# A change to a kernel

A Trainium2 kernel in raw Bass. Each change is traced through the code before it is run; then its result is given, and at the end why.

## The inputs

From the reference program:

~~~python
D_MODEL = 1024
BATCH = 1
SEQ = 256
DEPTH = 1
ATTN_GROUPS = ((128, 1), (512, 4), (2048, 16))
N_ATTN_GROUPS = len(ATTN_GROUPS)
ATTN_HEADS = 8
ATTN_HEAD_DIM = D_MODEL // 16
ATTN_GROUP_WIDTH = ATTN_HEADS * ATTN_HEAD_DIM
ATTN_QKV_WIDTH = N_ATTN_GROUPS * ATTN_GROUP_WIDTH
RET_HEADS = 4
RET_KEY_DIM = D_MODEL // 8
RET_VALUE_DIM = 2 * RET_KEY_DIM
RET_QK_WIDTH = RET_HEADS * RET_KEY_DIM
RET_V_WIDTH = RET_HEADS * RET_VALUE_DIM
RET_CHUNK = 128
N_BRANCHES = 2
IN_SPLITS = (ATTN_QKV_WIDTH, ATTN_QKV_WIDTH, ATTN_QKV_WIDTH,
             RET_QK_WIDTH, RET_QK_WIDTH, RET_V_WIDTH, RET_V_WIDTH,
             D_MODEL, D_MODEL)
IN_WIDTH = sum(IN_SPLITS)
N_EXPERT_GROUPS = 4
EXPERTS_PER_GROUP = 8
N_EXPERTS = N_EXPERT_GROUPS * EXPERTS_PER_GROUP
TOP_K_IN_GROUP = 2
EXPERT_FF = D_MODEL // 2
EPS = 1e-6
kernel_name = "hybrid_dilated_attn_retention_hmoe_block"
_drawn_inputs = setup_inputs
def setup_inputs(seed: int = 0) -> dict:
    key = jax.random.key(seed)
    ks = jax.random.split(key, 16)
    f32 = jnp.float32
    nrm = lambda k, shape, fan_in: jax.random.normal(k, shape, f32) * (fan_in ** -0.5)
    gain = lambda k, shape: 1.0 + 0.01 * jax.random.normal(k, shape, f32)
    return {
        "x": jax.random.normal(ks[0], (BATCH, SEQ, D_MODEL), f32),
        "g_mix": gain(ks[1], (DEPTH, D_MODEL)),
        "w_in": nrm(ks[2], (DEPTH, D_MODEL, IN_WIDTH), D_MODEL),
        "w_attn_branch": nrm(ks[3], (DEPTH, ATTN_GROUP_WIDTH, D_MODEL), ATTN_GROUP_WIDTH),
        "w_ret_branch": nrm(ks[4], (DEPTH, RET_V_WIDTH, D_MODEL), RET_V_WIDTH),
        "w_out": nrm(ks[5], (DEPTH, D_MODEL, D_MODEL), D_MODEL),
        "g_ffn": gain(ks[6], (DEPTH, D_MODEL)),
        "w_group_router": nrm(ks[7], (DEPTH, D_MODEL, N_EXPERT_GROUPS), D_MODEL),
        "b_group_router": 0.01 * jax.random.normal(ks[8], (DEPTH, N_EXPERT_GROUPS), f32),
        "w_expert_router": nrm(ks[9], (DEPTH, D_MODEL, N_EXPERTS), D_MODEL),
        "b_expert_router": 0.01 * jax.random.normal(ks[10], (DEPTH, N_EXPERTS), f32),
        "w_gate": nrm(ks[11], (DEPTH, N_EXPERTS, D_MODEL, EXPERT_FF), D_MODEL),
        "w_up": nrm(ks[12], (DEPTH, N_EXPERTS, D_MODEL, EXPERT_FF), D_MODEL),
        "w_down": nrm(ks[13], (DEPTH, N_EXPERTS, EXPERT_FF, D_MODEL), EXPERT_FF),
        "g_final": gain(ks[14], (D_MODEL,)),
    }
def setup_inputs(seed=0):
    import zlib
    import numpy as np
    out = dict(_drawn_inputs(seed))
    spreads = {}
    factors = {'b_group_router': 3.907, 'b_expert_router': 8.0, 'g_final': 33.124, 'g_ffn': 3.133}
    for name, (base, spread) in spreads.items():
        noise = np.random.default_rng([zlib.crc32(name.encode()), seed]).standard_normal(out[name].shape)
        drawn = base * np.exp(spread * noise) if base else spread * noise
        out[name] = __import__('jax').numpy.asarray(drawn.astype(out[name].dtype))
    for name, factor in factors.items():
        out[name] = (out[name] * factor).astype(out[name].dtype)
    return out
~~~

## The kernel

This version passes the check below. Parts that the changes do not touch are left out, as marked.

~~~python
from contextlib import ExitStack
import numpy as np
import concourse.bass as bass
from concourse import mybir
ALU = mybir.AluOpType
ACT = mybir.ActivationFunctionType
AX_X = mybir.AxisListType.X
F32 = mybir.dt.float32
F32R = mybir.dt.float32r
I32 = mybir.dt.int32
P = 128
GROUPS = ((128, 1), (512, 4), (2048, 16))
HEADS = 8
HEAD_DIM = 64
RET_HEADS = 4
N_GROUPS = 4
PER_GROUP = 8
EPS = 1e-6
SLOTS = 64
MASKED = -1e30
RING = 6
def chain(eng, sem, base):
    count = [0]
    def link(ins):
        count[0] += 1
        ins.then_inc(sem, 1)
        eng.wait_ge(sem, base + count[0])
    return link, count
def hybrid_block(nc, x, g_mix, w_in, w_attn, w_ret, w_out, g_ffn, w_router, b_router,
                 w_gate, w_up, w_down, g_final, out):
    T, D = x.shape
    TT = T // P
    KT = D // P
    NG = len(GROUPS)
    AW = HEADS * HEAD_DIM
    RK = D // 8
    RV = 2 * RK
    E, _, FF = w_gate.shape
    FT = FF // P
    NP = E // 2
    PAIRS = HEADS // 2
    NR = N_GROUPS + E
    ROUNDS = T // SLOTS
    CYCLE = 5
    CH = 4
    SLOT_N = 10
    HALF = D // 2
    assert NP % CYCLE == 1 and 6 * CYCLE % SLOT_N == 0
    assert TT == 2 and KT == 8 and RK == P and HALF == 512 and FT * P == 512 and E == N_GROUPS * PER_GROUP
    COL_Q, COL_K, COL_V = 0, NG * AW, 2 * NG * AW
    COL_RQ = 3 * NG * AW
    COL_RK = COL_RQ + RET_HEADS * RK
    COL_RV = COL_RK + RET_HEADS * RK
    COL_RG = COL_RV + RET_HEADS * RV
    COL_GA = COL_RG + RET_HEADS * RV
    COL_GR = COL_GA + D
# ... lines 57 to 59 left out
    wout_v = w_out.rearrange("(c p) n -> p c n", p=P)
    wg_v = w_gate.rearrange("e (p k) f -> e p (k f)", k=KT)
    wu_v = w_up.rearrange("e (p k) f -> e p (k f)", k=KT)
    wd_v = w_down.rearrange("e (c p) d -> e p c d", p=P)
    attn_v = [w_in_v[:, :, c:c + NG * AW].rearrange("p k (g n) -> p k g n", g=NG) for c in (COL_Q, COL_K, COL_V)]
    qk_v = w_in_v[:, :, COL_RQ:COL_RV].rearrange("p k (h n) -> p k h n", h=2)
# ... lines 66 to 68 left out
    with ExitStack() as ctx:
        def sb(name, shape, dt=F32):
            return ctx.enter_context(nc.sbuf_tensor(name, shape, dt))
        def sem(name):
            return ctx.enter_context(nc.semaphore(name))
        ps = ctx.enter_context(nc.psum_tensor("ps", [P, 8, 512], F32))
        RAW = 1024
# ... lines 76 to 88 left out
        before = sb("before", [P, P])
# ... lines 90 to 106 left out
        UC = [NG * T, NG * P]
        work = sb("work", [P, 4 * (UC[0] + UC[1])])
        def carve(at):
            def take(n):
                at[0] += n
                return work[:, at[0] - n:at[0]]
            return take
# ... lines 114 to 134 left out
        take = carve([0])
        xg = take(KT * P).rearrange("p (k s) -> p k s", k=KT)
        sg = take(FF)
        hid = take(FF)
        hidT = take(FT * P).rearrange("p (f s) -> p f s", f=FT)
        take = carve([D + KT * T])
        yS = take(D)
        take = carve([2 * D + FF])
        onehot = take(TT * P).rearrange("p (a s) -> p a s", a=TT)
        gated = take(TT * P).rearrange("p (a s) -> p a s", a=TT)
# ... lines 145 to 155 left out
        br = sb("br", [P, NR])
        lg = sb("lg", [P, TT, NR])
        ra = sb("ra", [P, TT, NR])
        rb = sb("rb", [P, TT, NR])
        r1 = sb("r1", [P, 12, TT])
        oh1 = sb("oh1", [P, TT, E])
        oh2 = sb("oh2", [P, TT, E])
        gate = sb("gate", [P, TT, E])
        sel = sb("sel", [P, TT, E])
        sel_all = sb("sel_all", [P, E])
        pos = sb("pos", [P, TT, E])
        fuller = sb("fuller", [NP, 1])
        begun = sb("begun", [NP, ROUNDS])
        rounds = sb("rounds", [NP, 1])
        sched = sb("sched", [1, 2, NP], I32)
        gatedT = sb("gatedT", [P, T])
        res = hn[:, :, :, :].rearrange("p a k q -> p a (k q)")
        s_x = [sem(f"s_x{t}") for t in range(TT)]
        s_gain = sem("s_gain")
        s_wr = sem("s_wr")
        raw_loaded = [sem(f"raw_loaded{s}") for s in range(CH)]
        hi_ready, lo_ready, chunk_used = sem("hi_ready"), sem("lo_ready"), sem("chunk_used")
        slot_loaded = [sem(f"slot_loaded{i}") for i in range(SLOT_N)]
        early = sem("early")
        second_up, second_down = sem("second_up"), sem("second_down")
        s_out = sem("s_out")
        const_ready = sem("const_ready")
        pool_chain = sem("pool_chain")
        dve_chain = sem("dve_chain")
        sq_done = sem("sq_done")
        ms_done = sem("ms_done")
        rstd_done = sem("rstd_done")
        hn_done = sem("hn_done")
        hT_psum = sem("hT_psum")
        hT_act = sem("hT_act")
        hT_dve = sem("hT_dve")
        zeros_ready = sem("zeros_ready")
        age_done = sem("age_done")
        decay_done = sem("decay_done")
        aq_ev, ak_ev, av_ev = sem("aq_ev"), sem("ak_ev"), sem("av_ev")
        as_done, as_chain, as_ready = sem("as_done"), sem("as_chain"), sem("as_ready")
        slope_chain = sem("slope_chain")
        ap_ready = sem("ap_ready")
        apt_done, apt_act, apt_dve = sem("apt_done"), sem("apt_act"), sem("apt_dve")
        ap_rden, ap_norm = sem("ap_rden"), sem("ap_norm")
        aoT_done, aoT_hi, aoT_lo = sem("aoT_done"), sem("aoT_hi"), sem("aoT_lo")
        rqk_ev, rv_ev = sem("rqk_ev"), sem("rv_ev")
        rat_done, rat_ev = sem("rat_done"), sem("rat_ev")
# ... lines 204 to 218 left out
        xg_act, xg_dve = sem("xg_act"), sem("xg_dve")
        gate_half = sem("gate_half")
        gate_done, up_done, silu_done, hid_ready = sem("gate_done"), sem("up_done"), sem("silu_done"), sem("hid_ready")
        hidT_done, hidT_ev = sem("hidT_done"), sem("hidT_ev")
        pgt_done, pgt_ev = sem("pgt_done"), sem("pgt_ev")
        down_done = [sem(f"down_done{h}") for h in range(2)]
        yS_ev = [sem(f"yS_ev{h}") for h in range(2)]
        stream_done = sem("stream_done")
        fin = sem("fin")
        GI = D // 256
        Q_RET = 3 * PAIRS
        Q_GATE = Q_RET + 3 * RET_HEADS
        Q_ATTN = Q_GATE + GI
        Q_WRET = Q_ATTN + PAIRS // CH
        Q_OUT = Q_WRET + 2 * RET_HEADS // CH
        QUADS = Q_OUT + KT // CH
        W_A, W_R, W_G, W_B = 2 * NG * P, 2 * RV, 2 * 512, D
        def raw(s, n):
            return ring[:, 0, s * RAW:s * RAW + n]
        def parts(s, n, steps):
            return [split[:, s, a, 0:n].rearrange("p (k n) -> p k n", k=steps) for a in range(2)]
        slots = [ring[:, s, :] for s in range(6)] + [oRT_slot[:, :], mid[:, :], store[:, :], hT_slot[:, :]]
        def tiles_of(m):
            return [(6 * m + j) % SLOT_N for j in range(6)]
        def loads_of(m, j):
            return sum((2 if b >= 4 else 1) * (tiles_of(a)[b] == tiles_of(m)[j]) for a in range(m + 1) for b in range(6))
        def bank(b, n=512):
            return ps[:, b, 0:n]
        def banks(b, n=1024):
            return ps[:, b:b + 2, :].rearrange("p b n -> p (b n)")[:, 0:n]
        def s_cols(u):
            return (banks(4, UC[0]), bank(6, UC[1]), banks(2, UC[0]), bank(7, UC[1]))[u]
        block = ctx.enter_context(nc.Block())
        @block.sync
        def _(sp):
            for t in range(TT):
                sp.dma_start(xs[:, t, :], x_v[:, t, :]).then_inc(s_x[t], 16)
            sp.dma_start(gain[:, :], g_mix.partition_broadcast(P)).then_inc(s_gain, 16)
            def load_quad(Q, piece):
                for s in range(CH):
                    if not isinstance(Q, int) or Q > 0:
                        sp.wait_ge(lo_ready, CH * Q + s + 1 - CH)
                    for m in range(2):
                        sp.dma_start(*piece(s, m)).then_inc(raw_loaded[s], 16)
            def columns_of(view, n_parts, width, i):
                def piece(s, m):
                    dst = raw(s, 2 * n_parts * width).rearrange("p (k g n) -> p k g n", k=2, g=n_parts)
                    return dst[:, m], view[:, 2 * s + m, :, bass.ds(i * width, width)]
                return piece
            def plain_columns(col, width, i):
                def piece(s, m):
                    dst = raw(s, 2 * width).rearrange("p (k n) -> p k n", k=2)
                    return dst[:, m], w_in_v[:, 2 * s + m, bass.ds(col + i * width, width)]
                return piece
            def full_rows(view, c):
                def piece(s, m):
                    return raw(s, D)[:, m * HALF:(m + 1) * HALF], view[:, c + s, m * HALF:(m + 1) * HALF]
                return piece
            def load_pair(i):
                for m in range(3):
                    load_quad(3 * i + m, columns_of(attn_v[m], NG, P, i))
            load_pair(0)
            with sp.Fori(1, PAIRS) as i:
                load_pair(i)
            def quarter(slot, src, i):
                sp.dma_start(ring[:, slot, bass.ds(i * 1024, 1024)], src).then_inc(early, 16)
            with sp.Fori(0, RET_HEADS) as i:
                load_quad(Q_RET + 3 * i, columns_of(qk_v, 2, RK, i))
                quarter(3, wu_v[1][:, bass.ds(i * 1024, 1024)], i)
                load_quad(Q_RET + 1 + 3 * i, plain_columns(COL_RV, RV, i))
                quarter(4, wd_v[0][:, bass.ds(i, 1), :].rearrange("p c n -> p (c n)"), i)
                load_quad(Q_RET + 2 + 3 * i, plain_columns(COL_RG, RV, i))
                quarter(5, wd_v[1][:, bass.ds(i, 1), :].rearrange("p c n -> p (c n)"), i)
            for s in (3, 4, 5):
                sp.sem_inc(slot_loaded[s], 16 if s == 3 else 32)
            with sp.Fori(0, GI) as i:
                load_quad(Q_GATE + i, columns_of(gates_v, 2, 256, i))
            for Q, view, c in ((Q_ATTN, wattn_v, 0), (Q_WRET, wret_v, 0), (Q_WRET + 1, wret_v, CH),
                               (Q_OUT, wout_v, 0), (Q_OUT + 1, wout_v, CH)):
                load_quad(Q, full_rows(view, c))
            sp.wait_ge(hn_done, TT)
            sp.dma_start(gain[:, :], g_ffn.partition_broadcast(P)).then_inc(s_gain, 16)
            def load_tile(p, m, j):
                slot = tiles_of(m)[j]
                view = (wg_v, wu_v, wd_v)[j // 2]
                src = view[2 * p + j % 2] if isinstance(p, int) else view[bass.ds(2 * p + j % 2, 1)]
                dst = slots[slot]
                if not isinstance(p, int):
                    src = src.rearrange("e p n -> (e p) n")
                sp.dma_start(dst, src).then_inc(slot_loaded[slot], 16)
            sp.wait_ge(chunk_used, CH * (Q_WRET + 2))
            load_tile(1, 1, 0)
            sp.wait_ge(b_ready, KT // 2)
            load_tile(1, 1, 1)
            sp.wait_ge(lo_ready, CH * QUADS)
            load_tile(0, 0, 0)
            sp.wait_ge(chunk_used, CH * QUADS)
            load_tile(0, 0, 1)
            load_tile(0, 0, 2)
            load_tile(1, 1, 2)
            load_tile(1, 1, 3)
            sp.wait_ge(hn_done, 2 * TT)
            sp.dma_start(gain[:, :], g_final.partition_broadcast(P)).then_inc(s_gain, 16)
            sp.wait_ge(sched_ready, 1)
            def rounds_before(p):
                return sp.value_load(sched[0:1, 1, bass.ds(p, 1) if not isinstance(p, int) else slice(p, p + 1)],
                                     min_val=1, max_val=ROUNDS * NP)
            def load_experts(p, m, first=0, halves=False):
                if first == 0:
                    before_last = rounds_before(p - 1)
                    sp.wait_ge(up_done, before_last)
                    load_tile(p, m, 0)
                    load_tile(p, m, 1)
                    sp.wait_ge(down_done[1], before_last)
                    if halves:
                        for h in range(2):
                            for j in (2, 3):
                                slot, words = tiles_of(m)[j], slice(h * 2048, (h + 1) * 2048)
                                sp.dma_start(slots[slot][:, words], wu_v[2 * p + j % 2][:, words]).then_inc(
                                    second_up if h else slot_loaded[slot], 16)
                    else:
                        load_tile(p, m, 2)
                        load_tile(p, m, 3)
                last = rounds_before(p)
                for a, read in ((0, gate_half), (1, gate_done)):
                    sp.wait_ge(read, last)
                    for j in (4, 5):
                        slot, e = tiles_of(m)[j], 2 * p + j % 2
                        steps, cols = slice(2 * a, 2 * a + 2), slice(0, HALF if halves else D)
                        src = wd_v[e] if isinstance(p, int) else wd_v[bass.ds(e, 1)].rearrange("e p c n -> (e p) c n")
                        sp.dma_start(slots[slot].rearrange("p (c n) -> p c n", c=FT)[:, steps, cols],
                                     src[:, steps, cols]).then_inc(slot_loaded[slot], 16)
                if halves:
                    for j in (4, 5):
                        sp.dma_start(slots[tiles_of(m)[j]].rearrange("p (c n) -> p c n", c=FT)[:, :, HALF:],
                                     wd_v[2 * p + j % 2][:, :, HALF:]).then_inc(second_down, 16)
            load_experts(1, 1, first=4)
            for m in range(2, CYCLE):
                load_experts(m, m)
            with sp.Fori(1, NP // CYCLE) as i:
                for m in range(CYCLE):
                    load_experts(CYCLE * i + m, m)
            load_experts(NP - 1, 0, halves=True)
            for t in range(TT):
                for h in range(2):
                    sp.wait_ge(fin, 2 * t + h + 1)
                    cols = slice(h * HALF, (h + 1) * HALF)
                    sp.dma_start(out_v[:, t, cols], res[:, t, cols]).then_inc(s_out, 16)
            sp.wait_ge(s_out, 16 * TT * 2)
        @block.gpsimd
        def _(pool):
            link, _n = chain(pool, pool_chain, 0)
            link(pool.memset(ident[:, :], 0.0))
            pool.affine_select(out=ident[:, :], in_=ident[:, :], compare_op=ALU.not_equal, fill=1.0, base=0,
                               pattern=[[-1, P]], channel_multiplier=1).then_inc(const_ready, 1)
            pool.memset(half_neg[:, :], -0.5).then_inc(const_ready, 1)
            def inv_root(n):
                for t in range(TT):
                    pool.wait_ge(ms_done, TT * n + t + 1)
                    pool.tensor_tensor(out=rstd[:, n, t:t + 1], in0=ms[:, n, t:t + 1], in1=half_neg[:, 0:1],
                                       op=ALU.pow).then_inc(rstd_done, 1)
# ... lines 380 to 401 left out
        def _(act):
            act.dma_start(wr[:, :, :], w_router.rearrange("(p k) n -> p k n", k=KT)).then_inc(s_wr, 16)
            act.dma_start(br[:, :], b_router.partition_broadcast(P)).then_inc(s_wr, 16)
            def high(Q, s, n):
                act.wait_ge(raw_loaded[s], 32 * Q + 32)
                if not isinstance(Q, int) or Q > 0:
                    act.wait_ge(chunk_used, CH * Q + s + 1 - CH)
                act.activation(split[:, s, 0, 0:n], raw(s, n), ACT.Copy).then_inc(hi_ready, 1)
# ... lines 410 to 414 left out
            def transposed_high(t):
                for h in range(2):
                    b = 2 * t + h
                    act.wait_ge(hT_psum, b + 1)
                    act.activation(hT[:, 0, 4 * h:4 * h + 4, t * P:(t + 1) * P],
                                   ps[:, b, :].rearrange("p (k t) -> p k t", k=4), ACT.Copy).then_inc(hT_act, 1)
# ... lines 421 to 430 left out
            def attention(i, n_next):
# ... lines 432 to 434 left out
                for j in range(2):
                    rows_j = slice(j * HEAD_DIM, (j + 1) * HEAD_DIM)
                    act.activation(qT[rows_j, j].rearrange("p g t -> p (g t)"), banks(0, NG * T)[rows_j], ACT.Copy,
                                   scale=float(HEAD_DIM) ** -0.5).then_inc(aq_ev, 1)
# ... lines 439 to 451 left out
                act.wait_ge(aoT_done, i + 1)
                at = slice(i, i + 1) if isinstance(i, int) else bass.ds(i, 1)
                act.activation(oAT[:, 0, at, :].rearrange("p a t -> p (a t)"), bank(4, T), ACT.Copy).then_inc(aoT_hi, 1)
            with act.Fori(0, PAIRS - 1) as i:
# ... lines 456 to 477 left out
            for q in range(GI):
                for s in range(CH):
                    high(Q_GATE + 1 + q, s, W_G if q < GI - 1 else W_B)
                act.wait_ge(chunk_used, CH * (Q_GATE + 1 + q))
                for a, dst in ((0, gateA), (1, gateR)):
# ... lines 483 to 495 left out
            def squares(n):
                for t in range(TT):
                    act.wait_ge(sq_done, TT * n + t)
                    if n == 1 and t == TT - 1:
                        act.wait_ge(chunk_used, CH * QUADS)
                    else:
                        act.wait_ge(stream_done, (TT - 1) * (n - 1) + t + 1)
                    act.activation(junk, banks(4 + 2 * t), ACT.Square, accum_out=ss[:, n, t:t + 1]).then_inc(sq_done, 1)
# ... lines 504 to 515 left out
            with act.Fori(0, NP) as p:
                R = act.value_load(sched[0:1, 0, bass.ds(p, 1)], min_val=1, max_val=ROUNDS)
                C = act.value_load(sched[0:1, 1, bass.ds(p, 1)], min_val=0, max_val=ROUNDS * NP)
                with act.Fori(0, R) as r:
                    n = C + r
                    act.wait_ge(gather_lo, n + 1)
                    act.activation(xg[:, 0:4, :].rearrange("p k s -> p (k s)"), bank(0), ACT.Copy).then_inc(xg_act, 1)
                    act.wait_ge(gate_done, n + 1)
                    act.activation(sg, bank(2), ACT.Silu).then_inc(silu_done, 1)
                    act.wait_ge(hidT_done, n + 1)
                    act.activation(hidT.rearrange("p f s -> p (f s)"), bank(0), ACT.Copy).then_inc(hidT_ev, 1)
                    for h in range(2):
                        act.wait_ge(down_done[h], n + 1)
                        act.activation(yS[:, h * HALF:(h + 1) * HALF], bank(2 + h), ACT.Copy).then_inc(yS_ev[h], 1)
            squares(2)
        @block.vector
        def _(dve):
            link, _n = chain(dve, dve_chain, 0)
            def low(Q, s, n):
                dve.wait_ge(hi_ready, CH * Q + s + 1)
                dve.tensor_tensor(split[:, s, 1, 0:n], raw(s, n), split[:, s, 0, 0:n].bitcast(F32),
                                  ALU.subtract).then_inc(lo_ready, 1)
            def mean_square(n):
                for t in range(TT):
                    dve.wait_ge(sq_done, TT * n + t + 1)
                    dve.tensor_scalar(ms[:, n, t:t + 1], ss[:, n, t:t + 1], 1.0 / D, EPS, ALU.mult,
                                      ALU.add).then_inc(ms_done, 1)
            def permuted(ap):
                return ap.rearrange("q (p k) -> q k p", k=KT)
            for j in range(2):
                link(dve.memset(slope[:, j:j + 1], 2.0 ** (-8.0 * (j + 1) / HEADS)))
            for j in range(2):
                dve.memset(qT[(1 - j) * HEAD_DIM:(2 - j) * HEAD_DIM, j], 0.0).then_inc(zeros_ready, 1)
            dve.sem_inc(aoT_lo, 1)
            dve.sem_inc(roT_lo, 1)
            mean_square(0)
            dve.wait_ge(s_gain, 16)
# ... lines 553 to 556 left out
            def transposed_low(t):
                for h in range(2):
                    b = 2 * t + h
                    dve.wait_ge(hT_act, b + 1)
                    steps, tokens = slice(4 * h, 4 * h + 4), slice(t * P, (t + 1) * P)
                    dve.tensor_tensor(hT[:, 1, steps, tokens], ps[:, b, :].rearrange("p (k t) -> p k t", k=4),
                                      hT[:, 0, steps, tokens].bitcast(F32), ALU.subtract).then_inc(hT_dve, 1)
            low(0, 0, W_A)
            low(0, 1, W_A)
# ... lines 566 to 581 left out
            def attention(i, n_next):
# ... lines 583 to 589 left out
                def normalise(u):
                    dve.wait_ge(ap_ready, 4 * i + u + 1)
                    dve.reciprocal(rden[:, u:u + 1], den[:, u:u + 1]).then_inc(ap_rden, 1)
                    dve.wait_ge(ap_rden, 4 * i + u + 1)
                    dve.tensor_scalar(probs[u], probs[u], rden[:, u:u + 1], None, ALU.mult).then_inc(ap_norm, 1)
                for u in range(4):
                    span = T if u % 2 == 0 else P
                    dve.wait_ge(as_done, 4 * i + u + 1)
                    dve.scalar_tensor_tensor(probs[u].rearrange("p (g s) -> p g s", g=NG),
# ... lines 599 to 605 left out
                for u in range(1, 4):
                    normalise(u)
                dve.tensor_scalar(slope[:, :], slope[:, :], 2.0 ** (-16.0 / HEADS), None, ALU.mult).then_inc(slope_chain, 1)
                dve.wait_ge(chunk_used, CH * (3 * i + 3))
                dve.tensor_copy(vA.rearrange("p a g n -> p a (g n)"), ps[:, 0:2, 0:NG * P]).then_inc(av_ev, 1)
# ... lines 611 to 615 left out
                dve.wait_ge(aoT_hi, i + 1)
                at = slice(i, i + 1) if isinstance(i, int) else bass.ds(i, 1)
                dve.tensor_tensor(oAT[:, 1, at, :].rearrange("p a t -> p (a t)"), bank(4, T),
                                  oAT[:, 0, at, :].bitcast(F32).rearrange("p a t -> p (a t)"),
# ... lines 620 to 626 left out
            def retention(i, n_next):
# ... lines 628 to 650 left out
                dve.wait_ge(r_aggr, TT * i + TT)
                dve.tensor_scalar(meanvar[:, :, 1], meanvar[:, :, 1], EPS, None, ALU.add).then_inc(rvar, 1)
                low(Q_RET + 3 + 3 * i, 2, n_next)
                dve.wait_ge(rrstd, i + 1)
# ... lines 655 to 665 left out
            for q in range(GI):
                for s in range(CH):
                    low(Q_GATE + 1 + q, s, W_G if q < GI - 1 else W_B)
                if q == 0:
                    dve.wait_ge(roT_hi, RET_HEADS + 1)
# ... lines 671 to 676 left out
            for b in range(KT // 2):
                if b < KT // 2 - 1:
                    dve.wait_ge(bA_done, b + 1)
                else:
                    dve.wait_ge(chunk_used, CH * (Q_ATTN + 1))
                dve.tensor_tensor(merged[:, 2 * b:2 * b + 2, :], ps[:, 4 + b, :].rearrange("p (c t) -> p c t", c=2),
# ... lines 683 to 688 left out
            for b in range(KT // 2):
                tiles = slice(2 * b, 2 * b + 2)
                if b < KT // 2 - 1:
                    dve.wait_ge(bR_done, b + 1)
                else:
                    dve.wait_ge(chunk_used, CH * (Q_WRET + 2))
                dve.tensor_tensor(mtmp, ps[:, b, :].rearrange("p (c t) -> p c t", c=2), gateR[:, tiles, :],
                                  ALU.mult).then_inc(b_tmp, 1)
                dve.wait_ge(b_tmp, b + 1)
                dve.tensor_tensor(merged[:, tiles, :], merged[:, tiles, :], mtmp, ALU.add).then_inc(b_sum, 1)
                if b == 0:
                    low(Q_OUT, CH - 1, W_B)
                dve.wait_ge(b_hi, b + 1)
                dve.tensor_tensor(hT[:, 1, tiles, :], merged[:, tiles, :], hT[:, 0, tiles, :].bitcast(F32),
                                  ALU.subtract).then_inc(b_ready, 1)
            for s in range(CH):
# ... lines 705 to 716 left out
            for h in range(2):
                dve.memset(yS[:, h * HALF:(h + 1) * HALF], 0.0).then_inc(yS_ev[h], 1)
            dve.wait_ge(s_wr, 32)
            dve.wait_ge(logits_done, 1)
            dve.wait_ge(const_ready, 7)
            def per_row(k, n):
                return r1[:, k, :].unsqueeze(2).to_broadcast([P, TT, n])
# ... lines 724 to 730 left out
            def first_of(hits, n, k, dst):
                ids = rev_ids[:, 0:n].unsqueeze(1).to_broadcast([P, TT, n])
                link(dve.tensor_tensor(hits, hits, ids, ALU.mult))
                link(dve.tensor_reduce(r1[:, k, :], hits, AX_X, ALU.max))
                link(dve.tensor_tensor(dst, hits, per_row(k, n), ALU.is_equal))
# ... lines 736 to 751 left out
            dve.wait_ge(e2exp, 1)
            link(dve.tensor_scalar(r1[:, 9, :], r1[:, 6, :], 1.0, None, ALU.add))
            link(dve.tensor_tensor(r1[:, 9, :], r1[:, 9, :], r1[:, 2, :], ALU.mult))
            dve.wait_ge(cnt_done, 1)
            link(dve.tensor_scalar(fuller[:, :], ps[0:NP, 2, 0:1], 1.0, None, ALU.max))
            link(dve.tensor_tensor(fuller[:, :], fuller[:, :], ps[0:NP, 2, 1:2], ALU.max))
            link(dve.tensor_scalar(begun[:, :], slot_ids[0:NP, 0:ROUNDS * SLOTS:SLOTS], fuller[:, 0:1], None, ALU.is_le))
            dve.tensor_reduce(rounds[:, :], begun[:, :], AX_X, ALU.add).then_inc(rounds_ready, 1)
            link(dve.reciprocal(r1[:, 10, :], r1[:, 9, :]))
# ... lines 761 to 772 left out
            with dve.Fori(0, NP) as p:
                R = dve.value_load(sched[0:1, 0, bass.ds(p, 1)], min_val=1, max_val=ROUNDS)
                C = dve.value_load(sched[0:1, 1, bass.ds(p, 1)], min_val=0, max_val=ROUNDS * NP)
                with dve.Fori(0, R) as r:
                    n = C + r
                    ids = slot_ids[:, bass.ds(r * SLOTS, SLOTS)]
                    def each(table, t):
                        return table[:, t, bass.ds(2 * p, 2)].unsqueeze(2).to_broadcast([P, 2, SLOTS])
# ... lines 781 to 789 left out
                    dve.wait_ge(gather_hi, n + 1)
                    dve.tensor_copy(xg[:, 4:8, :].rearrange("p k s -> p (k s)"), bank(1)).then_inc(xg_dve, 1)
                    dve.wait_ge(silu_done, n + 1)
                    dve.wait_ge(up_done, n + 1)
                    dve.tensor_tensor(hid, sg, bank(3), ALU.mult).then_inc(hid_ready, 1)
                    dve.wait_ge(pgt_done, n + 1)
# ... lines 796 to 798 left out
            for t in range(TT):
                dve.wait_ge(rstd_done, 2 * TT + t + 1)
                for h in range(2):
                    cols = slice(h * HALF, (h + 1) * HALF)
                    dve.scalar_tensor_tensor(res[:, t, cols], bank(4 + 2 * t + h), rstd[:, 2, t:t + 1], gain[:, cols],
                                             ALU.mult, ALU.mult).then_inc(fin, 1)
        @block.tensor
        def _(pe):
            def mm(o, l, r, start, stop, shared=False):
                return pe.matmul(o, lhsT=l, rhs=r, start=start, stop=stop, skip_group_check=shared)
            def mm3(o, l, r, start):
                mm(o, l[0], r[0], start, False, True)
                mm(o, l[0], r[1], False, False, True)
                return mm(o, l[1], r[0], False, False, True)
            def transpose_rows(n):
                for t in range(TT):
                    pe.wait_ge(hn_done, TT * n + t + 1)
                    for k in range(KT):
                        ins = pe.transpose(ps[:, 2 * t + k // 4, (k % 4) * P:(k % 4 + 1) * P], hn[:, t, k, :],
                                           ident[:, :])
                        if k in (3, 7):
                            ins.then_inc(hT_psum, 1)
            def quad(Q, n, steps, use, chunks=range(CH)):
                for s in chunks:
                    pe.wait_ge(lo_ready, CH * Q + s + 1)
                    ins = use(s, parts(s, n, steps))
                    ins.then_inc(chunk_used, 1)
            def columns(n_tiles, b, w_words):
                def use(s, w):
                    for kk in range(2):
                        k = 2 * s + kk
                        for c in range(n_tiles):
                            o = ps[:, b + c // 2, (c % 2) * T:(c % 2 + 1) * T]
                            ins = mm3(o, [w[a][:, kk, c * P:(c + 1) * P] for a in range(2)],
                                      [hT[:, a, k, :] for a in range(2)], k == 0 and c % 2 == 0)
                    return ins
                return use
            def rows(outs, own_bank):
                def use(s, w):
                    for kk in range(2):
                        k = 2 * s + kk
                        for t in range(TT):
                            ins = mm3(outs[t], [hT[:, a, k, t * P:(t + 1) * P] for a in range(2)],
                                      [w[a][:, kk, :] for a in range(2)], k == 0 and (own_bank or t == 0))
                    return ins
                return use
# ... lines 845 to 885 left out
            def transpose_ret(i):
                pe.wait_ge(r_out, i + 1)
                pe.wait_ge(roT_lo, i + 1)
                for c in range(2):
                    for t in range(TT):
                        ins = pe.transpose(ps[:, 5, c * T + t * P:c * T + (t + 1) * P], oR[:, t, c * P:(c + 1) * P],
                                           ident[:, :])
                ins.then_inc(roT_done, 1)
# ... lines 894 to 915 left out
            def branch(outs_from, c0, tile_of, oT, n_c, done):
                def use(s, w):
                    c = c0 + s
                    for j in range(KT):
                        ins = mm3(ps[:, outs_from + j // 2, (j % 2) * T:(j % 2 + 1) * T],
                                  [w[a][:, 0, j * P:(j + 1) * P] for a in range(2)],
                                  [oT[:, a, tile_of(c), :] for a in range(2)], c == 0 and j % 2 == 0)
                        if c == n_c - 1 and j % 2 == 1 and j < KT - 1:
                            ins.then_inc(done, 1)
                    return ins
                return use
# ... lines 927 to 934 left out
            for t in range(TT):
                for h in range(2):
                    mm(ps[:, 4 + 2 * t + h, :], ident[:, :], xs[:, t, h * HALF:(h + 1) * HALF], True, False, True)
            def project_out(j0):
                def use(s, w):
                    j = j0 + s
                    pe.wait_ge(b_ready, j // 2 + 1)
                    for t in range(TT):
                        for h in range(2):
                            ins = mm3(ps[:, 4 + 2 * t + h, :], [hT[:, a, j, t * P:(t + 1) * P] for a in range(2)],
                                      [w[a][:, 0, h * HALF:(h + 1) * HALF] for a in range(2)], False)
                        if j == KT - 1 and t == 0:
                            ins.then_inc(stream_done, 1)
                    return ins
                return use
# ... lines 950 to 952 left out
            pe.wait_ge(s_wr, 32)
            for t in range(TT):
                pe.wait_ge(hT_act, 2 * TT + t + 1)
                pe.wait_ge(hT_dve, 2 * TT + t + 1)
                for k in range(KT):
                    ins = mm(ps[:, 0, t * 64:t * 64 + NR], h2T[:, k, t * P:(t + 1) * P], wr[:, k, :], k == 0, k == KT - 1)
            ins.then_inc(logits_done, 1)
            pe.wait_ge(sel_ready, 1)
            pe.wait_ge(const_ready, 7)
            chosen = sel_all[:, :].rearrange("p (n j) -> p j n", j=2)
            for j in range(2):
                ins = mm(ps[0:NP, 2, j:j + 1], chosen[:, j, :], ones[:, 0:1], True, True)
            ins.then_inc(cnt_done, 1)
            mm(ps[:, 1, 0:E], before[:, :], sel[:, 0, :], True, True)
            mm(ps[:, 1, E:2 * E], ones[:, :], sel[:, 0, :], True, False)
            mm(ps[:, 1, E:2 * E], before[:, :], sel[:, 1, :], False, True).then_inc(pos_done, 1)
            pe.wait_ge(rounds_ready, 1)
            mm(ps[0:1, 3, 0:NP], rounds[:, :], ident[0:NP, 0:NP], True, True)
            mm(ps[0:1, 3, NP:2 * NP], rounds[:, :], before[0:NP, 0:NP], True, True).then_inc(sched_psum, 1)
            def scatter(h, t):
                return mm(ps[:, 4 + 2 * t + h, :], gatedT[:, t * P:(t + 1) * P], yS[:, h * HALF:(h + 1) * HALF],
                          False, False, True)
            def both(b, w, steps, left, cols, halfway=None, half_done=None):
                for k in range(steps):
                    if halfway is not None and k == steps // 2:
                        pe.wait_ge(halfway, 32)
                    if half_done is not None and k == steps // 2:
                        ins.then_inc(half_done, 1)
                    for j in range(2):
                        ins = mm(ps[j * SLOTS:(j + 1) * SLOTS, b, :], left[:, k, j * SLOTS:(j + 1) * SLOTS],
                                 w[j][:, k, cols], k == 0, k == steps - 1)
                return ins
            pe.wait_ge(sched_ready, 1)
            def experts(p, m, i):
                at = bass.ds(p, 1) if not isinstance(p, int) else slice(p, p + 1)
                R = pe.value_load(sched[0:1, 0, at], min_val=1, max_val=ROUNDS)
                C = pe.value_load(sched[0:1, 1, at], min_val=0, max_val=ROUNDS * NP)
                tiles = [slots[s] for s in tiles_of(m)]
                w_gate, w_up = ([w.rearrange("p (k n) -> p k n", k=KT) for w in tiles[a:a + 2]] for a in (0, 2))
                w_down = [w.rearrange("p (c n) -> p c n", c=FT) for w in tiles[4:6]]
                def wait_tiles(*which):
                    for j in which:
                        pe.wait_ge(slot_loaded[tiles_of(m)[j]], 16 * (8 * CYCLE // SLOT_N) * i + 16 * loads_of(m, j))
                with pe.Fori(0, R) as r:
                    n = C + r
                    pe.wait_ge(P_built, TT * n + TT)
                    pe.wait_ge(pgt_ev, n + 1)
                    for k in range(KT):
                        for t in range(TT):
                            ins = mm(ps[:, k // 4, (k % 4) * P:(k % 4 + 1) * P], hn[:, t, k, :], onehot[:, t, :],
                                     t == 0, t == TT - 1)
                        if k in (3, 7):
                            ins.then_inc(gather_lo if k == 3 else gather_hi, 1)
                    pe.wait_ge(yS_ev[0], n + 1)
                    scatter(0, 0)
                    pe.wait_ge(xg_act, n + 1)
                    pe.wait_ge(xg_dve, n + 1)
                    wait_tiles(0, 1)
                    both(2, w_gate, KT, xg, slice(0, FF), half_done=gate_half).then_inc(gate_done, 1)
                    pe.wait_ge(yS_ev[1], n + 1)
                    wait_tiles(2, 3)
                    both(3, w_up, KT, xg, slice(0, FF), second_up if isinstance(p, int) else None).then_inc(up_done, 1)
                    scatter(0, 1)
                    for t in range(TT):
                        scatter(1, t)
                    pe.wait_ge(hid_ready, n + 1)
                    for f in range(FT):
                        ins = pe.transpose(ps[:, 0, f * P:(f + 1) * P], hid[:, f * P:(f + 1) * P], ident[:, :])
                    ins.then_inc(hidT_done, 1)
                    pe.wait_ge(Pg_built, TT * n + TT)
                    for t in range(TT):
                        ins = pe.transpose(ps[:, 1, t * P:(t + 1) * P], gated[:, t, :], ident[:, :])
                    ins.then_inc(pgt_done, 1)
                    pe.wait_ge(hidT_ev, n + 1)
                    wait_tiles(4, 5)
                    for h in range(2):
                        if h == 1 and isinstance(p, int):
                            pe.wait_ge(second_down, 32)
                        both(2 + h, w_down, FT, hidT, slice(h * HALF, (h + 1) * HALF)).then_inc(down_done[h], 1)
            pe.wait_ge(early, 16 * 3 * RET_HEADS)
            with pe.Fori(0, NP // CYCLE) as i:
                for m in range(CYCLE):
                    experts(CYCLE * i + m, m, i)
            experts(NP - 1, 0, NP // CYCLE)
            CL = pe.value_load(sched[0:1, 1, NP - 1:NP], min_val=0, max_val=ROUNDS * NP)
            RL = pe.value_load(sched[0:1, 0, NP - 1:NP], min_val=1, max_val=ROUNDS)
            n = CL + RL
            pe.wait_ge(pgt_ev, n + 1)
            pe.wait_ge(yS_ev[0], n + 1)
            for t in range(TT):
                scatter(0, t)
            pe.wait_ge(yS_ev[1], n + 1)
            for t in range(TT):
                scatter(1, t).then_inc(stream_done, 1)
_OUT = (1, 256, 1024)
def kernel(x, g_mix, w_in, w_attn_branch, w_ret_branch, w_out, g_ffn, w_group_router, b_group_router,
           w_expert_router, b_expert_router, w_gate, w_up, w_down, g_final):
    import concourse.bacc as _bacc
    from concourse.bass_utils import run_bass_kernel_spmd as _run
    nc = _bacc.Bacc("TRN2", target_bir_lowering=False, num_devices=1)
    given = {
        "x": np.asarray(x)[0],
# ... lines 1055 to 1061 left out
        "b_router": np.concatenate([np.asarray(b_group_router)[0], np.asarray(b_expert_router)[0]]),
        "w_gate": np.asarray(w_gate)[0],
        "w_up": np.asarray(w_up)[0],
        "w_down": np.asarray(w_down)[0],
        "g_final": np.asarray(g_final),
    }
    arrays = {f"in_{n}": np.ascontiguousarray(a) for n, a in given.items()}
    aps = {n: nc.dram_tensor(f"in_{n}", arrays[f"in_{n}"].shape, mybir.dt.from_np(arrays[f"in_{n}"].dtype),
                             kind="ExternalInput").ap() for n in given}
    out = nc.dram_tensor("out_0", _OUT[1:], F32, kind="ExternalOutput").ap()
# ... lines 1072 to 1075 left out
~~~

## The check

Each version is built for the chip and then run in the instruction-level simulator with its race detector on. The run must end, and the outputs must be finite and agree with the reference within bounds. A version can fail by a data race, a semaphore race, a deadlock, NaN or inf, wrong values, a read of memory that it has not written, or a refusal by the build. The simulator fills memory that was never written with NaN and refuses most reads of bytes that still belong to an earlier tile.

## Change 1, to the kernel above

~~~diff
--- before.py
+++ after.py
@@ -177,7 +177,7 @@
         hi_ready, lo_ready, chunk_used = sem("hi_ready"), sem("lo_ready"), sem("chunk_used")
         slot_loaded = [sem(f"slot_loaded{i}") for i in range(SLOT_N)]
         early = sem("early")
-        second_up, second_down = sem("second_up"), sem("second_down")
+        second_gate, second_up, second_down = sem("second_gate"), sem("second_up"), sem("second_down")
         s_out = sem("s_out")
         const_ready = sem("const_ready")
         pool_chain = sem("pool_chain")
@@ -326,19 +326,17 @@
             def load_experts(p, m, first=0, halves=False):
                 if first == 0:
                     before_last = rounds_before(p - 1)
-                    sp.wait_ge(up_done, before_last)
-                    load_tile(p, m, 0)
-                    load_tile(p, m, 1)
-                    sp.wait_ge(down_done[1], before_last)
-                    if halves:
-                        for h in range(2):
-                            for j in (2, 3):
+                    for tiles, view, read, second in (((0, 1), wg_v, up_done, second_gate),
+                                                      ((2, 3), wu_v, down_done[1], second_up)):
+                        sp.wait_ge(read, before_last)
+                        for h in range(2 if halves else 0):
+                            for j in tiles:
                                 slot, words = tiles_of(m)[j], slice(h * 2048, (h + 1) * 2048)
-                                sp.dma_start(slots[slot][:, words], wu_v[2 * p + j % 2][:, words]).then_inc(
-                                    second_up if h else slot_loaded[slot], 16)
-                    else:
-                        load_tile(p, m, 2)
-                        load_tile(p, m, 3)
+                                sp.dma_start(slots[slot][:, words], view[2 * p + j % 2][:, words]).then_inc(
+                                    second if h else slot_loaded[slot], 16)
+                        if not halves:
+                            for j in tiles:
+                                load_tile(p, m, j)
                 last = rounds_before(p)
                 for a, read in ((0, gate_half), (1, gate_done)):
                     sp.wait_ge(read, last)
@@ -973,14 +971,15 @@
                 return mm(ps[:, 4 + 2 * t + h, :], gatedT[:, t * P:(t + 1) * P], yS[:, h * HALF:(h + 1) * HALF],
                           False, False, True)
             def both(b, w, steps, left, cols, halfway=None, half_done=None):
-                for k in range(steps):
-                    if halfway is not None and k == steps // 2:
+                n_steps = left.shape[1]
+                for k in steps:
+                    if halfway is not None and k == n_steps // 2:
                         pe.wait_ge(halfway, 32)
-                    if half_done is not None and k == steps // 2:
+                    if half_done is not None and k == n_steps // 2:
                         ins.then_inc(half_done, 1)
                     for j in range(2):
                         ins = mm(ps[j * SLOTS:(j + 1) * SLOTS, b, :], left[:, k, j * SLOTS:(j + 1) * SLOTS],
-                                 w[j][:, k, cols], k == 0, k == steps - 1)
+                                 w[j][:, k, cols], k == 0, k == n_steps - 1)
                 return ins
             pe.wait_ge(sched_ready, 1)
             def experts(p, m, i):
@@ -990,9 +989,10 @@
                 tiles = [slots[s] for s in tiles_of(m)]
                 w_gate, w_up = ([w.rearrange("p (k n) -> p k n", k=KT) for w in tiles[a:a + 2]] for a in (0, 2))
                 w_down = [w.rearrange("p (c n) -> p c n", c=FT) for w in tiles[4:6]]
-                def wait_tiles(*which):
+                def wait_tiles(*which, less=0):
                     for j in which:
-                        pe.wait_ge(slot_loaded[tiles_of(m)[j]], 16 * (8 * CYCLE // SLOT_N) * i + 16 * loads_of(m, j))
+                        pe.wait_ge(slot_loaded[tiles_of(m)[j]],
+                                   16 * (8 * CYCLE // SLOT_N) * i + 16 * (loads_of(m, j) - less))
                 with pe.Fori(0, R) as r:
                     n = C + r
                     pe.wait_ge(P_built, TT * n + TT)
@@ -1008,10 +1008,10 @@
                     pe.wait_ge(xg_act, n + 1)
                     pe.wait_ge(xg_dve, n + 1)
                     wait_tiles(0, 1)
-                    both(2, w_gate, KT, xg, slice(0, FF), half_done=gate_half).then_inc(gate_done, 1)
+                    both(2, w_gate, range(KT), xg, slice(0, FF), second_gate if isinstance(p, int) else None, gate_half).then_inc(gate_done, 1)
                     pe.wait_ge(yS_ev[1], n + 1)
                     wait_tiles(2, 3)
-                    both(3, w_up, KT, xg, slice(0, FF), second_up if isinstance(p, int) else None).then_inc(up_done, 1)
+                    both(3, w_up, range(KT), xg, slice(0, FF), second_up if isinstance(p, int) else None).then_inc(up_done, 1)
                     scatter(0, 1)
                     for t in range(TT):
                         scatter(1, t)
@@ -1024,11 +1024,21 @@
                         ins = pe.transpose(ps[:, 1, t * P:(t + 1) * P], gated[:, t, :], ident[:, :])
                     ins.then_inc(pgt_done, 1)
                     pe.wait_ge(hidT_ev, n + 1)
-                    wait_tiles(4, 5)
-                    for h in range(2):
-                        if h == 1 and isinstance(p, int):
-                            pe.wait_ge(second_down, 32)
-                        both(2 + h, w_down, FT, hidT, slice(h * HALF, (h + 1) * HALF)).then_inc(down_done[h], 1)
+                    if isinstance(p, int):
+                        wait_tiles(4, 5)
+                        for h in range(2):
+                            if h == 1:
+                                pe.wait_ge(second_down, 32)
+                            both(2 + h, w_down, range(FT), hidT,
+                                 slice(h * HALF, (h + 1) * HALF)).then_inc(down_done[h], 1)
+                    else:
+                        wait_tiles(4, 5, less=1)
+                        for h in range(2):
+                            both(2 + h, w_down, range(FT // 2), hidT, slice(h * HALF, (h + 1) * HALF))
+                        wait_tiles(4, 5)
+                        for h in range(2):
+                            both(2 + h, w_down, range(FT // 2, FT), hidT,
+                                 slice(h * HALF, (h + 1) * HALF)).then_inc(down_done[h], 1)
             pe.wait_ge(early, 16 * 3 * RET_HEADS)
             with pe.Fori(0, NP // CYCLE) as i:
                 for m in range(CYCLE):
~~~

### Trace

1. Hunks in order.
 - Semaphores: `second_gate` is added beside `second_up` and `second_down`.
 - `load_experts`: one loop over gate tiles (0, 1) and up tiles (2, 3). With `halves`, the gate tiles also load in two halves, the second on `second_gate`.
 - `both`: `steps` becomes a range, and `n_steps = left.shape[1]` sets start, stop and halfway.
 - `wait_tiles`: a `less` argument lowers the awaited count by 16*less.
 - Gate and up calls: `range(KT)`; the gate call takes `second_gate` for an int p.
 - Down product: int p keeps full steps. Loop pairs run steps 0-1 into banks 2 and 3 after `less=1`, then steps 2-3 after the full wait.

2. Load order for a non-halves pair. `range(2 if halves else 0)` is empty, so SP waits `up_done`, loads tiles 0 and 1, waits `down_done[1]`, and loads tiles 2 and 3. That is the old order with the old increments.

3. Last pair: p = 15, m = 0, slots 0-5. Gate slots 0 and 1 each get words 0-2047 on `slot_loaded[slot]` (+16) and words 2048-4095 on `second_gate` (+16 each, 32 in all). Is the PE's first gate wait reachable? In `experts(15, 0, 3)`, `wait_tiles(0, 1)` asks 16*4*3 + 16*1 = 208. Three cycles give slot 0 four loads each (m=0 one, m=1 two as a down tile, m=3 one), which is 192; the half load makes 208. One transfer supplies the last 16. The second half is awaited by `pe.wait_ge(halfway, 32)` at k == 4, and 4 steps * 512 words = 2048 is the boundary. 32 is the full total of the two second-half transfers, so no intermediate count is used.

4. Can the last pair hang? SP issues both gate halves before its `down_done[1]` wait and before the `gate_half` wait for `rounds_before(15)`, which counts only rounds of pairs 0 to 14. The PE's k == 4 wait needs only transfers issued after `up_done` of pair 13. In `both`, the wait is placed before `ins.then_inc(half_done, 1)`, but `ins` is still the k = 3 matmul, so `gate_half` is attached to the same instruction as before. No cycle appears.

5. Shapes in `both`. `xg` is rearranged to "p k s" with k = 8, so `n_steps` is 8 and halfway is 4. `hidT` has f = 4, so `n_steps` is 4. For `range(2)`, k == 0 starts and no step stops; for `range(2, 4)`, k == 3 stops. In the down calls `half_done` is None, so `ins` is not read before it is assigned. All four steps still reach each output.

6. Does splitting the accumulation harm PSUM? Bank 2 gets steps 0-1, bank 3 steps 0-1, bank 2 steps 2-3, bank 3 steps 2-3. The two groups lie in different banks, and within a bank j = 0 and j = 1 use partitions 0-63 and 64-127, which are different quadrants. The Trainium skill's PSUM page says a starting matmul clears the written bits of its own bank over the quadrants it writes, so neither group clears the other.

7. Does the earlier write to bank 3 meet a reader? DVE's `hid` product reads bank 3 and signals `hid_ready`, which the PE awaited before the transposes. ACT's Silu read of bank 2 precedes it through `silu_done`. Later ACT evacuates bank 2 after `down_done[0]`, which sits on the k = 3, j = 1 matmul; the PE is then writing bank 3. In the next round `yS_ev[0]` and `yS_ev[1]` protect banks 2 and 3. Those accesses are ordered.

8. The new wait: which increments can meet `less=1`? Down tiles are loaded by
`for a, read in ((0, gate_half), (1, gate_done)):` with `sp.wait_ge(read, last)` and `.then_inc(slot_loaded[slot], 16)`. Both halves of one tile increment the same semaphore. For pair 0 (slots 4 and 5) the loads come early: `sp.sem_inc(slot_loaded[s], ... 32)` makes the count 32, and the waits ask 16 and 32. That trip rests on the `early` wait and is harmless.

9. Pair 1, m = 1, i = 0: `tiles_of(1)` = [6, 7, 8, 9, 0, 1], so down tiles are slots 0 and 1. `loads_of(1, 4)` for slot 0 is 1 + 2 = 3. The PE waits `slot_loaded[0]` >= 32, then >= 48. Pair 0's gate load left 16. Half a = 0 takes it toward 32 and half a = 1 toward 48.

10. Does anything hold back a = 1 until a = 0 has landed? SP waits `gate_half` >= `rounds_before(1)`, issues a = 0 for both slots, waits `gate_done` >= the same value, and issues a = 1. `gate_done` comes from the PE's gate matmuls of pair 0, four steps later, and says nothing of the first transfer. The PE's own wait comes much later, so both transfers can be in flight on `slot_loaded[0]`. The Trainium skill's DMA page says each of up to 16 engines posts its own +1, and that with two DMAs in flight on one semaphore, the later one's early completions can fill the earlier one's count. A value of 32 may therefore be, for example, 10 increments from a = 0 and 6 from a = 1, with partitions of steps 0-1 not yet written.

11. Could same-queue order close it? Both go out on SP, but the same page says completion is not FIFO per issuing engine. No other line between the a = 0 load and the PE's `both(2 + h, w_down, range(FT // 2), ...)` waits for that half alone. The old code waited only for the full 48, where every increment is needed. The suspicion stands.

12. Middle trip: pair 7, m = 2, i = 1: down slots 6 and 7. For slot 6, `loads_of(2, 4)` = 1 + 2 = 3, so the waits are 64 + 32 = 96 and 64 + 48 = 112, again with both transfers able to be in flight. It recurs in loop pairs 1 to 14. The last pair uses the full wait in its int branch, with the right halves on `second_down`, so it is sound.

13. Remaining: `second_gate` is one more semaphore; it is only incremented by SP's queue and awaited by the PE. No new buffer or operand kind is added.

14. Weighing: values, banks and liveness hold. The one fault is the intermediate wait on `slot_loaded`, which increments of two unordered transfers can satisfy, first met at pair 1. The reads of steps 0-1 would then also be unordered with their write, but the root and likely first report is the semaphore itself. The forecast is a semaphore race.

Verdict before the run: it fails with a semaphore race (chance of passing: 8 in 100).

### Result

The version failed with a semaphore race.

~~~text
SemaphoreRace: PE (I-4096) waits for semaphore $111 slot_loaded0 >= 32, which can be met by SP (I-622) (incremented it to 32) and also by SP (I-625) (incremented it to 48): on hardware the wait may pass after either.
~~~

## Trying a fix

Steps 9 to 11 found this fault. PE I-4096 is pair 1's `less=1` wait, `slot_loaded0` >= 32. SP I-622 (a = 0) makes 32 and I-625 (a = 1) makes 48, with no landing wait between them. Loop pairs share it; SP must await a = 0 per slot, needing no new semaphore.

~~~diff
--- before.py
+++ after.py
@@ -324,5 +324,5 @@
                 return sp.value_load(sched[0:1, 1, bass.ds(p, 1) if not isinstance(p, int) else slice(p, p + 1)],
                                      min_val=1, max_val=ROUNDS * NP)
-            def load_experts(p, m, first=0, halves=False):
+            def load_experts(p, m, first=0, halves=False, i=0):
                 if first == 0:
                     before_last = rounds_before(p - 1)
@@ -343,4 +343,7 @@
                     for j in (4, 5):
                         slot, e = tiles_of(m)[j], 2 * p + j % 2
+                        if a and not halves:
+                            sp.wait_ge(slot_loaded[slot],
+                                       16 * (8 * CYCLE // SLOT_N) * i + 16 * (loads_of(m, j) - 1))
                         steps, cols = slice(2 * a, 2 * a + 2), slice(0, HALF if halves else D)
                         src = wd_v[e] if isinstance(p, int) else wd_v[bass.ds(e, 1)].rearrange("e p c n -> (e p) c n")
@@ -356,5 +359,5 @@
             with sp.Fori(1, NP // CYCLE) as i:
                 for m in range(CYCLE):
-                    load_experts(CYCLE * i + m, m)
+                    load_experts(CYCLE * i + m, m, i=i)
             load_experts(NP - 1, 0, halves=True)
             for t in range(TT):
~~~

SP awaits the same count as the PE before it issues a = 1, so the later increments follow every counted one. The count is 32 for pair 1 and 96 for slot 6 in pair 7. SP waits only on transfers already issued, so no cycle of waits should form. The risks are a wrong count in another trip, the extra register arithmetic on SP, and a data race in the split product that the first report hid. Chance of passing: 88 in 100.

The patched version passed the check.

The pass confirms that ordering a = 1 behind a = 0 on each slot meets the check; it was not run on a chip. The patch cures the fault with more order than needed. It gives up the overlap of a tile's two half loads, and SP holds back its later loads too, where a separate semaphore for the first halves could keep both in flight. The `less=1` wait and the split down product stay. The last pair needs no such wait, since the PE awaits its full count.

## Why change 1 failed

The Trainium skill's DMA page decides the case: up to 16 engines each post +1, so a later DMA's early completions can fill an earlier one's count. On a shared DMA semaphore, an uncounted increment is safe only when it is ordered after the wait or after the counted increments, and here it was after neither. Before the change, the PE waited only for the full count. A chip would be exposed too: the page reports stale partitions from this pattern on trn2. This kernel on a chip: not run.

The trace in hindsight. The forecast was right, and step 10 decided it, with the counts of step 9. Recounted, these hold: slot 0 gains 4 increments of 16 per cycle, so 208 for the last pair; pair 7 waits for 96 and 112; pair 0 asks 16 and 32. One slip, on which nothing rests: step 1 says `n_steps` sets the start too, but the start is still `k == 0`, as step 5 has it. The result settles the doubt of steps 8 to 11. The patched version keeps `second_gate` and the split down product and passed, which supports steps 3 to 7 in the simulator only. The unordered read of steps 0-1 named in step 14 is gone there, since the `less=1` count can no longer be filled by a = 1.

To carry over. When a wait on a shared DMA semaphore is lowered to an intermediate count so that part of the data can be used early, check whether a later transfer on that semaphore can be issued before the earlier one is known to have landed.
